# A change to a kernel

A Trainium2 kernel in Tile for eight cores. Each change is traced through the code before it is run; then its result is given, and at the end why.

## The inputs

From the reference program:

~~~python
D_MODEL = 2048
BATCH = 1
SEQ = 1024
DEPTH = 1
D_MIX = D_MODEL
D_HGRN = D_MIX // 2
D_GLA = D_MIX - D_HGRN
HGRN_DK = 128
HGRN_HEADS = D_HGRN // HGRN_DK
HGRN_DV = D_HGRN // HGRN_HEADS
GLA_HEADS = 4
GLA_DK_TOTAL = D_GLA // 2
GLA_DK = GLA_DK_TOTAL // GLA_HEADS
GLA_DV = D_GLA // GLA_HEADS
GLA_GATE_RANK = 16
GLA_GATE_TAU = 16.0
PLE_DIM = 256
CHUNK = 64
EPS = 1e-6
IN_SPLITS = [D_HGRN, D_HGRN, D_HGRN, D_HGRN,
             GLA_DK_TOTAL, GLA_DK_TOTAL, D_GLA, D_GLA,
             GLA_GATE_RANK]
D_IN = sum(IN_SPLITS)
kernel_name = "hgrn2_gla_parallel_heads_ple"
_drawn_inputs = setup_float32
def setup_float32(seed: int = 0) -> dict:
    key = jax.random.key(0)
    ks = jax.random.split(key, 16)
    f32 = jnp.float32
    nrm = lambda k, shape, s: (jax.random.normal(k, shape, f32) * s)
    gain = lambda k, shape: 1.0 + 0.02 * jax.random.normal(k, shape, f32)
    return {
        "x": jax.random.normal(ks[0], (BATCH, SEQ, D_MODEL), f32),
        "p": jax.random.normal(ks[1], (DEPTH, BATCH, SEQ, PLE_DIM), f32),
        "norm_mix_w": gain(ks[2], (DEPTH, D_MODEL)),
        "w_in": nrm(ks[3], (DEPTH, D_MODEL, D_IN), D_MODEL ** -0.5),
        "hgrn_lb": nrm(ks[4], (DEPTH + 1, D_HGRN), 0.1),
        "gla_gate_w2": nrm(ks[5], (DEPTH, GLA_GATE_RANK, GLA_DK_TOTAL), GLA_GATE_RANK ** -0.5),
        "gla_gate_b": nrm(ks[6], (DEPTH, GLA_DK_TOTAL), 0.01),
        "hgrn_norm_w": gain(ks[7], (DEPTH, D_HGRN)),
        "gla_norm_w": gain(ks[8], (DEPTH, D_GLA)),
        "w_out": nrm(ks[9], (DEPTH, D_MIX, D_MODEL), D_MIX ** -0.5),
        "ple_proj": nrm(ks[10], (DEPTH, PLE_DIM, D_MODEL), PLE_DIM ** -0.5),
        "ple_norm_w": gain(ks[11], (DEPTH, D_MODEL)),
        "ple_gate_norm_w": gain(ks[12], (DEPTH, D_MODEL)),
        "ple_gate_w": nrm(ks[13], (DEPTH, D_MODEL, D_MODEL), D_MODEL ** -0.5),
        "ple_gate_b": nrm(ks[14], (DEPTH, D_MODEL), 0.01),
        "final_norm_w": gain(ks[15], (D_MODEL,)),
    }
def setup_float32(seed=0):
    import zlib
    import numpy as np
    out = dict(_drawn_inputs(seed))
    spreads = {}
    factors = {'norm_mix_w': 3.28,
     'hgrn_lb': 8.0,
     'gla_gate_b': 30.002,
     'hgrn_norm_w': 86.989,
     'gla_norm_w': 91.462,
     'ple_norm_w': 200.0,
     'ple_gate_norm_w': 64.0,
     'ple_gate_b': 200.0,
     'final_norm_w': 20.712}
    for name, (base, spread) in spreads.items():
        noise = np.random.default_rng([zlib.crc32(name.encode()), seed]).standard_normal(out[name].shape)
        drawn = base * np.exp(spread * noise) if base else spread * noise
        out[name] = __import__('jax').numpy.asarray(drawn.astype(out[name].dtype))
    for name, factor in factors.items():
        out[name] = (out[name] * factor).astype(out[name].dtype)
    return out
def setup_inputs():
    return {k: jnp.asarray(v).astype(jnp.bfloat16) for k, v in setup_float32(0).items()}
~~~

## The kernel

This version passes the check below.

~~~python
import numpy as np
from concourse import bass, mybir
from concourse.libnrt import PhysicalAddress, get_dma_mask_from_physical, logical_to_physical_core_id
from concourse.kernels.custom_comms.operand import DstId, remote_transfer
BF = mybir.dt.bfloat16
F32 = mybir.dt.float32
U16 = mybir.dt.uint16
ACT = mybir.ActivationFunctionType
OP = mybir.AluOpType
AX = mybir.AxisListType
POOL = mybir.EngineType.Pool
SP = mybir.EngineType.SP
DVE = mybir.EngineType.DVE
PEE = mybir.EngineType.PE
RG = [list(range(8))]
D = 2048
KT = 16
EPS = 1e-6
SCALE = 128.0 ** -0.5
LEVELS = (2, 4, 8, 16, 32, 64)
T = 512
def input_shard_spec():
    return {}
def core_of(arm, r):
    pd = logical_to_physical_core_id(arm.logical - arm.logical % 8 + r, arm.node_id_4, trn_type="TRN2")
    return PhysicalAddress.from_phys(pd), get_dma_mask_from_physical(int(arm) % 128, pd)
def level_masks():
    j = np.arange(128)[:, None]
    i = np.arange(128)[None, :]
    ms = [((j // 2 == i // 2) & (j <= i))]
    for m in (2, 4, 8):
        ms.append((j // (2 * m) == i // (2 * m)) & (j % (2 * m) < m) & (i % (2 * m) >= m))
    return np.stack([m.astype(np.float32) for m in ms], 1)
def halves(t, m):
    v = t.rearrange("p (n two m) -> p n two m", two=2, m=m)
    return v[:, :, 0, :], v[:, :, 1, :]
def kernel(tc, ins, outs):
    nc = tc.nc
    V, S, G, PE = nc.vector, nc.scalar, nc.gpsimd, nc.tensor
    x, out, w_in = ins["x"][0], outs[0][0], ins["w_in"][0]
    pid = nc.partition_id()
    half = pid // 4
    hg = pid % 4
    with (
        tc.sbuf_pool(name="big", bufs=1) as big,
        tc.sbuf_pool(name="one", bufs=1) as one,
        tc.sbuf_pool(name="two", bufs=2) as two,
        tc.psum_pool(name="pacc", bufs=3) as pacc,
        tc.psum_pool(name="ptp", bufs=2) as ptp,
        tc.psum_pool(name="psc", bufs=3) as psc,
    ):
        def acc(shape=(128, 512), dt=F32):
            return pacc.tile(list(shape), dt, name="acc", tag="acc")
        def tps(shape, dt=BF):
            return ptp.tile(list(shape), dt, name="tp", tag="tp")
        def scb(shape=(128, 4, 128), dt=F32):
            return psc.tile(list(shape), dt, name="sc", tag="sc")
        WH, WG, GAT = 0, 32768, 32768 + 25088
        wh = big.tile([128, KT, 1024], BF, name="wh", offset=WH)
        wg = big.tile([128, KT, 784], BF, name="wg", offset=WG)
        xt = [big.tile([128, D], BF, name=f"xt{i}", offset=GAT + 4096 * i) for i in range(4)]
        xs = [big.tile([128, D], BF, name=f"xs{i}", offset=GAT + 16384 + 4096 * i) for i in range(2)]
        idf = big.tile([128, 128], F32, name="idf", offset=GAT + 24576)
        mkf = big.tile([128, 512], F32, name="mkf", offset=GAT + 25088)
        po = big.tile([128, 4, 256], BF, name="po", offset=GAT + 27136)
        scr = big.tile([128, D], BF, name="scr", offset=GAT + 29184)
        UT = GAT + 32896
        SL = UT + 16384
        uT = big.tile([128, KT, T], BF, name="uT", offset=UT)
        def wload(dst, col, n):
            nc.sync.dma_start(out=dst, in_=w_in[:, bass.ds(col, n)].rearrange("(k p) c -> p k c", p=128))
        def xload(i):
            nc.sync.dma_start(out=xt[i][:], in_=x[bass.ds(half * 512 + i * 128, 128), :])
        ident_d = nc.inline_tensor(np.eye(128, dtype=np.float32), name="ident_f32")
        masks_d = nc.inline_tensor(level_masks().reshape(128, 512), name="masks_f32")
        warm = one.tile([1, 8], F32, name="warm")
        V.memset(warm[:], 0.0)
        S.activation(out=warm[:], in_=warm[:], func=ACT.Silu)
        xload(0)
        nc.scalar.dma_start(out=idf[:], in_=ident_d[:, :])
        rows = one.tile([16, 2, 128], BF, name="rows")
        w2 = one.tile([16, 128], BF, name="w2")
        def row(i, n, ap):
            nc.sync.dma_start(out=rows[i:i + n, 1, :], in_=ap.rearrange("(a p) -> a p", p=128))
        nc.scalar.dma_start(out=rows[:, 0, :], in_=ins["norm_mix_w"][0].rearrange("(a p) -> a p", p=128))
        wload(wh[:, :, 0:256], hg * 256 + 2048, 256)
        xload(1)
        xload(2)
        xload(3)
        wload(wh[:, :, 512:768], hg * 256 + 1024, 256)
        wload(wh[:, :, 768:1024], hg * 256, 256)
        for a in range(2):
            row(4 + 2 * a, 2, ins["hgrn_lb"][a, bass.ds(hg * 256, 256)])
        row(8, 2, ins["hgrn_norm_w"][0, bass.ds(hg * 256, 256)])
        row(10, 2, ins["gla_norm_w"][0, bass.ds(hg * 256, 256)])
        row(12, 1, ins["gla_gate_b"][0, bass.ds(hg * 128, 128)])
        row(0, 4, ins["ple_gate_norm_w"][0, bass.ds(hg * 512, 512)])
        nc.sync.dma_start(out=w2[:], in_=ins["gla_gate_w2"][0, :, bass.ds(hg * 128, 128)])
        nc.sync.dma_start(out=mkf[:], in_=masks_d[:, :])
        wload(wg[:, :, 0:256], hg * 256 + 5120, 256)
        nc.sync.dma_start(out=wg[:, :, 256:272], in_=w_in[:, 7168:7184].rearrange("(k p) c -> p k c", p=128))
        wload(wg[:, :, 272:400], hg * 128 + 4608, 128)
        wload(wg[:, :, 400:528], hg * 128 + 4096, 128)
        wload(wh[:, :, 256:512], hg * 256 + 3072, 256)
        wload(wg[:, :, 528:784], hg * 256 + 6144, 256)
        nc.sync.dma_start(out=po[:], in_=ins["p"][0, 0, bass.ds(half * 512, 512), :].rearrange("(b p) c -> p b c", p=128))
        plw = one.tile([128, 2, 512], BF, name="plw")
        nc.sync.dma_start(out=plw[:], in_=ins["ple_proj"][0, :, bass.ds(hg * 512, 512)].rearrange("(k p) c -> p k c", p=128))
        pnw = one.tile([128, 512], BF, name="pnw")
        nc.sync.dma_start(out=pnw[:], in_=ins["ple_norm_w"][0:1, bass.ds(hg * 512, 512)].to_broadcast((128, 512)))
        mhalf = one.tile([128, 4], F32, name="mhalf")
        G.memset(mhalf[:], -0.5)
        def rsqrt_into(dst, src):
            G.tensor_tensor(out=dst, in0=src, in1=mhalf[:, 0:src.shape[1]], op=OP.pow)
        ident = one.tile([128, 128], BF, name="ident")
        V.tensor_copy(out=ident[:], in_=idf[:])
        prf = one.tile([128, 32], F32, name="prf")
        def params(i, n):
            prp = tps((128, 16))
            PE.transpose(prp[:, 0:n], rows[0:n, i, :], ident[0:n, 0:n])
            V.tensor_copy(out=prf[:, 16 * i:16 * i + n], in_=prp[:, 0:n])
        params(0, 16)
        nmw, pgw, gb1 = prf[:, 0:16], prf[:, 16:20], prf[:, 28:29]
        vH = one.tile([128, 4, 256], BF, name="vH")
        vG = one.tile([128, 4, 256], BF, name="vG")
        sz = one.tile([128, 4, 512], BF, name="sz")
        st = one.tile([128, 4, 4], F32, name="st")
        def token_proj(i, w, c, n):
            ps = acc((128, n))
            for k in range(KT):
                PE.matmul(ps[:], lhsT=uT[:, k, i * 128:(i + 1) * 128], rhs=w[:, k, c:c + n], start=(k == 0), stop=(k == KT - 1))
            return ps
        def make_u(i):
            s_ = st[:, i, :]
            S.activation(out=scr[:, 0:1024], in_=xt[i][:, 0:1024], func=ACT.Square, accum_out=s_[:, 0:1])
            if i == 0:
                V.scalar_tensor_tensor(out=scr[:, 1024:2048], in0=xt[i][:, 1024:2048], scalar=1.0, in1=xt[i][:, 1024:2048], op0=OP.mult, op1=OP.mult, accum_out=s_[:, 1:2])
            else:
                S.activation(out=scr[:, 1024:2048], in_=xt[i][:, 1024:2048], func=ACT.Square, accum_out=s_[:, 1:2])
            V.tensor_add(out=s_[:, 2:3], in0=s_[:, 0:1], in1=s_[:, 1:2])
            V.tensor_scalar(out=s_[:, 2:3], in0=s_[:, 2:3], scalar1=1.0 / D, scalar2=EPS, op0=OP.mult, op1=OP.add)
            rsqrt_into(s_[:, 3:4], s_[:, 2:3])
            V.tensor_scalar(out=xs[i % 2][:], in0=xt[i][:], scalar1=s_[:, 3:4], scalar2=None, op0=OP.mult)
            for q2 in range(2):
                tp = scb((128, 8, 128), BF)
                for a in range(8):
                    k = q2 * 8 + a
                    PE.transpose(tp[:, a, :], xs[i % 2][:, k * 128:(k + 1) * 128], ident[:])
                V.tensor_tensor(out=uT[:, q2 * 8:q2 * 8 + 8, i * 128:(i + 1) * 128], in0=tp[:], in1=nmw[:, q2 * 8:q2 * 8 + 8, None].to_broadcast((128, 8, 128)), op=OP.mult)
        with tc.manual_schedule(engines={DVE, POOL}):
            for i in range(4):
                make_u(i)
        for i in range(4):
            ps = token_proj(i, wh, 0, 256)
            S.copy(out=vH[:, i, :], in_=ps[:])
        params(1, 13)
        dl = one.tile([128, 2], F32, name="dl")
        V.tensor_sub(out=dl[:], in0=prf[:, 20:22], in1=prf[:, 22:24])
        lb = one.tile([128, 2], F32, name="lb")
        S.activation(out=lb[:], in_=dl[:], func=ACT.Tanh, scale=0.5)
        V.tensor_scalar(out=lb[:], in0=lb[:], scalar1=0.5, scalar2=0.5, op0=OP.mult, op1=OP.add)
        c0 = one.tile([128, 2], F32, name="c0")
        V.tensor_scalar(out=c0[:], in0=lb[:], scalar1=0.5, scalar2=0.5, op0=OP.mult, op1=OP.add)
        c1 = one.tile([128, 2], F32, name="c1")
        V.tensor_scalar(out=c1[:], in0=lb[:], scalar1=-0.5, scalar2=0.5, op0=OP.mult, op1=OP.add)
        c1n = one.tile([128, 2], F32, name="c1n")
        V.tensor_scalar(out=c1n[:], in0=lb[:], scalar1=0.5, scalar2=-0.5, op0=OP.mult, op1=OP.add)
        nws = one.tile([128, 4], F32, name="nws")
        V.tensor_scalar(out=nws[:, 0:2], in0=prf[:, 26:28], scalar1=SCALE, scalar2=None, op0=OP.mult)
        V.tensor_scalar(out=nws[:, 2:4], in0=prf[:, 24:26], scalar1=SCALE, scalar2=None, op0=OP.mult)
        mk = one.tile([128, 4, 128], U16, name="mk")
        G.tensor_copy(out=mk[:].rearrange("p a b -> p (a b)"), in_=mkf[:])
        Kz = [[one.tile([128, T], BF, name=f"kz{i}{j}") for j in range(2)] for i in range(2)]
        for a in Kz:
            for b in a:
                G.memset(b[:], 0.0)
        Ab = [one.tile([128, 4, 128], BF, name=f"Ab{i}") for i in range(3)]
        for a in Ab:
            G.memset(a[:], 0.0)
        Qi = [one.tile([128, T], BF, name=f"Qi{i}") for i in range(3)]
        Sl = big.tile([128, 4, 512], F32, name="Sl", offset=SL)
        Sb = one.tile([128, 3, 512], BF, name="Sb")
        Sf = [one.tile([128, 256], BF, name=f"Sf{i}") for i in range(2)]
        Sin = [one.tile([128, 256], BF, name=f"Sin{i}") for i in range(2)]
        for s_ in Sin:
            G.memset(s_[:], 0.0)
        Pc = one.tile([128, 3, 4], F32, name="Pc")
        OFF = (256, 384, 0)
        DV = (128, 128, 256)
        def t16(name, bufs=2):
            return two.tile([128, T], BF, name=name, tag=name, bufs=bufs)
        def t32(name, bufs=2):
            return two.tile([128, T], F32, name=name, tag=name, bufs=bufs)
        def feat_proj(w, c):
            ps = acc()
            for k in range(KT):
                PE.matmul(ps[:], lhsT=w[:, k, c:c + 128], rhs=uT[:, k, :], start=(k == 0), stop=(k == KT - 1))
            return ps
        def ladder(hd, q, k, F):
            kev, kod = Kz[hd % 2]
            R = t32("R")
            r = {}
            f0, f1 = halves(F[:], 1)
            r0, r1 = halves(R[:], 1)
            q0, q1 = halves(q[:], 1)
            k0, k1 = halves(k[:], 1)
            Q1 = t16("Q1")
            a0, a1 = halves(Q1[:], 1)
            G.memset(r1, 1.0)
            G.tensor_copy(out=halves(kev[:], 1)[0], in_=k0)
            G.tensor_copy(out=halves(kod[:], 1)[1], in_=k1)
            S.copy(out=a0, in_=q0)
            S.copy(out=r0, in_=f1)
            V.tensor_mul(out=a1, in0=q1, in1=f1)
            V.tensor_mul(out=f1, in0=f1, in1=f0)
            for m in LEVELS:
                X = t16(f"X{m}", 1 if m > 16 else 2)
                x0, x1 = halves(X[:], m)
                f0, f1 = halves(F[:], m)
                r0, r1 = halves(R[:], m)
                q0, q1 = halves(q[:], m)
                k0, k1 = halves(k[:], m)
                n = T // (2 * m)
                V.tensor_mul(out=x0, in0=k0, in1=r0)
                V.tensor_mul(out=x1, in0=q1, in1=f1)
                V.tensor_mul(out=r0, in0=r0, in1=f1[:, :, m - 1:m].to_broadcast((128, n, m)))
                V.tensor_mul(out=f1, in0=f1, in1=f0[:, :, m - 1:m].to_broadcast((128, n, m)))
                r[m] = X
            Ks = t16("Ks", 1)
            V.tensor_mul(out=Ks[:], in0=k[:], in1=R[:])
            V.tensor_mul(out=Qi[hd][:], in0=q[:], in1=F[:])
            V.tensor_copy(out=Pc[:, hd, 0:3], in_=F[:].rearrange("p (c t) -> p c t", t=128)[:, 0:3, 127])
            r.update(kev=kev, kod=kod, Q1=Q1, q=q, Ks=Ks, F=F)
            return r
        def state(hd, r):
            dv = DV[hd]
            v = (vH[:, :, 0:128], vH[:, :, 128:256], vG[:])[hd]
            o = OFF[hd]
            kp = tps((128, 4, 128))
            for c in range(4):
                PE.transpose(kp[:, c, :], r["Ks"][:, c * 128:(c + 1) * 128], ident[:])
            kT = two.tile([128, 4, 128], BF, name="kT", tag="kT", bufs=1)
            S.copy(out=kT[:], in_=kp[:])
            for c2 in range(0, 4, 512 // dv):
                sp = scb((128, 512 // dv, dv))
                for c in range(c2, c2 + 512 // dv):
                    PE.matmul(sp[:, c - c2, :], lhsT=kT[:, c, :], rhs=v[:, c, :], start=True, stop=True)
                for c in range(c2, c2 + 512 // dv):
                    if c == 0:
                        V.tensor_copy(out=Sl[:, 0, o:o + dv], in_=sp[:, 0, :])
                    else:
                        V.scalar_tensor_tensor(out=Sl[:, c, o:o + dv], in0=Sl[:, c - 1, o:o + dv], scalar=r["F"][:, c * 128 + 127:c * 128 + 128], in1=sp[:, c - c2, :], op0=OP.mult, op1=OP.add)
            S.copy(out=Sf[0][:, o - 256:o - 256 + dv] if hd < 2 else Sf[1][:], in_=Sl[:, 3, o:o + dv])
            for c in (1, 2):
                V.tensor_mul(out=Pc[:, hd, c:c + 1], in0=Pc[:, hd, c:c + 1], in1=Pc[:, hd, c - 1:c])
        def carry(hd):
            o, dv = OFF[hd], DV[hd]
            si = Sin[1][:] if hd == 2 else Sin[0][:, o - 256:o - 256 + dv]
            for c in range(3):
                V.scalar_tensor_tensor(out=Sb[:, c, o:o + dv], in0=si, scalar=Pc[:, hd, c:c + 1], in1=Sl[:, c, o:o + dv], op0=OP.mult, op1=OP.add)
        def scores(hd, r):
            A = Ab[hd]
            ch = [slice(c * 128, (c + 1) * 128) for c in range(4)]
            for i, m in enumerate((1, 2, 4, 8)):
                ps = scb()
                for c in range(4):
                    if m == 1:
                        PE.matmul(ps[:, c, :], lhsT=r["kev"][:, ch[c]], rhs=r["Q1"][:, ch[c]], start=True, stop=False)
                        PE.matmul(ps[:, c, :], lhsT=r["kod"][:, ch[c]], rhs=r["q"][:, ch[c]], start=False, stop=True)
                    else:
                        PE.matmul(ps[:, c, :], lhsT=r[m][:, ch[c]], rhs=r[m][:, ch[c]], start=True, stop=True)
                V.copy_predicated(out=A[:], mask=mk[:, i:i + 1, :].to_broadcast((128, 4, 128)), data=ps[:])
            for m in (16, 32, 64):
                ps = scb()
                for c in range(4):
                    PE.matmul(ps[:, c, :], lhsT=r[m][:, ch[c]], rhs=r[m][:, ch[c]], start=True, stop=True)
                for b in range(0, 128, 2 * m):
                    S.copy(out=A[b:b + m, :, b + m:b + 2 * m], in_=ps[b:b + m, :, b + m:b + 2 * m])
        raw, lad = {}, {}
        for hd in range(2):
            ps = feat_proj(wh, 512 + hd * 128)
            th = t32("R")
            S.activation(out=th[:], in_=ps[:], func=ACT.Tanh, scale=0.5)
            F = t32("F")
            V.tensor_scalar(out=F[:], in0=th[:], scalar1=c1[:, hd:hd + 1], scalar2=c0[:, hd:hd + 1], op0=OP.mult, op1=OP.add)
            k_ = t16("k")
            V.tensor_scalar(out=k_[:], in0=th[:], scalar1=c1n[:, hd:hd + 1], scalar2=c1[:, hd:hd + 1], op0=OP.mult, op1=OP.add)
            ps = feat_proj(wh, 768 + hd * 128)
            q_ = t16("q")
            S.activation(out=q_[:], in_=ps[:], func=ACT.Silu)
            raw[hd] = (q_, k_, F)
        lad[0] = ladder(0, *raw[0])
        glr = one.tile([128, 4, 16], BF, name="glr")
        for i in range(4):
            ps = token_proj(i, wg, 0, 272)
            S.copy(out=vG[:, i, :], in_=ps[:, 0:256])
            S.copy(out=glr[:, i, :], in_=ps[:, 256:272])
        glrT_p = tps((16, T))
        for i in range(4):
            PE.transpose(glrT_p[:, i * 128:(i + 1) * 128], glr[:, i, :], ident[:])
        glrT = one.tile([16, T], BF, name="glrT")
        S.copy(out=glrT[:], in_=glrT_p[:])
        Yb = [one.tile([128, 4, 512], BF, name=f"Yb{b}") for b in range(4)]
        Hb = [one.tile([128, 4, 516], U16, name=f"Hb{b}") for b in range(4)]
        Fs = [one.tile([128, 4, 2], U16, name=f"Fs{b}") for b in range(4)]
        gat = [big.tile([128, 8, 512], BF, name=f"gat{b}", offset=GAT + 8224 * b) for b in range(4)]
        lg = acc()
        PE.matmul(lg[:], lhsT=w2[:], rhs=glrT[:], start=True, stop=True)
        ab, mx, mn = [big.tile([128, T], F32, name=f"gt{i}", offset=GAT + 2048 * i) for i in range(3)]
        gb1n = one.tile([128, 1], F32, name="gb1n")
        V.tensor_scalar(out=gb1n[:], in0=gb1, scalar1=-1.0, scalar2=None, op0=OP.mult)
        S.activation(out=ab[:], in_=lg[:], func=ACT.Abs, bias=gb1)
        S.activation(out=mx[:], in_=lg[:], func=ACT.Relu, scale=-1.0, bias=gb1n[:])
        S.activation(out=ab[:], in_=ab[:], func=ACT.Exp, scale=-1.0)
        S.activation(out=ab[:], in_=ab[:], func=ACT.Ln, bias=1.0)
        G.tensor_tensor(out=mn[:], in0=mx[:], in1=ab[:], op=OP.add)
        gF = t32("F")
        S.activation(out=gF[:], in_=mn[:], func=ACT.Exp, scale=-1.0 / 16.0)
        pT_p = scb((128, 2, 512), BF)
        for a in range(2):
            for b in range(4):
                PE.transpose(pT_p[:, a, b * 128:(b + 1) * 128], po[:, b, a * 128:(a + 1) * 128], ident[:])
        pT = one.tile([128, 2, 512], BF, name="pT")
        S.copy(out=pT[:], in_=pT_p[:])
        with tc.collective(replica_groups=RG, shared_outs=[t[:] for t in (*Sin, *Yb, *Hb, *Fs, *gat)], sems=18) as cc:
            def send_state(i):
                for arm in tc.SwitchCoreId([POOL], n=512):
                    me = arm.logical % 8
                    if me < 4:
                        pa, m = core_of(arm, me + 4)
                        cc.remote_dma(Sin[i][:], Sf[i][:], remote_sem=cc.sems[i], pid=pa.pnc, routing_id=pa.rid, dma_engine_mask=m)
                    else:
                        cc.wait_entry_barrier(synchronizes=[])
                        cc.wait_inc(cc.sems[i], 8, acquire=[Sin[i][:]])
            def share(sem, src, dst):
                for arm in tc.SwitchCoreId([POOL], n=512):
                    me = arm.logical % 8
                    tr = []
                    for d in range(4):
                        pa, m = core_of(arm, me - me % 4 + d)
                        assert m == 0xFFFF
                        tr.append(remote_transfer(dst_ids=[DstId(rid=pa.rid, pnc=pa.pnc)], dma_engine_mask=0xF << (4 * d),
                                                  remote_sem=cc.sems[sem].sem, src=src[:], dst=dst[:, me % 4, :]))
                    cc.remote_dma_fused(tr)
                cc.wait_inc(cc.sems[sem], 16, acquire=[dst[:]])
            def z_proj(i, w, c, o):
                ps = token_proj(i, w, c, 256)
                S.activation(out=sz[:, i, o:o + 256], in_=ps[:], func=ACT.Silu)
            state(0, lad[0])
            scores(0, lad[0])
            lad[1] = ladder(1, *raw[1])
            ps_k = feat_proj(wg, 272)
            gk = t16("k")
            S.copy(out=gk[:], in_=ps_k[:])
            ps_q = feat_proj(wg, 400)
            gq = t16("q")
            S.copy(out=gq[:], in_=ps_q[:])
            state(1, lad[1])
            send_state(0)
            scores(1, lad[1])
            lad[2] = ladder(2, gq, gk, gF)
            for hd in range(2):
                carry(hd)
            for i in range(4):
                z_proj(i, wh, 256, 256)
            z_proj(0, wg, 528, 0)
            z_proj(1, wg, 528, 0)
            state(2, lad[2])
            send_state(1)
            scores(2, lad[2])
            z_proj(2, wg, 528, 0)
            z_proj(3, wg, 528, 0)
            carry(2)
            wo = big.tile([128, KT, 512], BF, name="wo", offset=WH)
            gw = big.tile([128, KT, 512], BF, name="gw", offset=WH + 16384)
            nc.sync.dma_start(out=wo[:], in_=ins["w_out"][0, :, bass.ds(hg * 512, 512)].rearrange("(k p) c -> p k c", p=128))
            nc.sync.dma_start(out=gw[:], in_=ins["ple_gate_w"][0, :, bass.ds(hg * 512, 512)].rearrange("(k p) c -> p k c", p=128))
            wg_at = [WG]
            ut_at = [UT]
            def late(at, shape, dt, name):
                n = int(np.prod(shape[1:])) * (4 if dt == F32 else 2)
                t = big.tile(list(shape), dt, name=name, offset=at[0])
                at[0] += (n + 31) // 32 * 32
                return t
            rot = {}
            def spin(name, dt=BF, n=512):
                if name not in rot:
                    rot[name] = [0, [late(wg_at, (128, n), dt, f"{name}{i}") for i in range(2)]]
                r_ = rot[name]
                r_[0] += 1
                return r_[1][r_[0] % 2]
            xq = late(wg_at, (128, 4, 512), BF, "xq")
            nc.sync.dma_start(out=xq[:], in_=x[bass.ds(half * 512, 512), bass.ds(hg * 512, 512)].rearrange("(b p) c -> p b c", p=128))
            gbb = late(ut_at, (128, 512), BF, "gbb")
            nc.sync.dma_start(out=gbb[:], in_=ins["ple_gate_b"][0:1, bass.ds(hg * 512, 512)].to_broadcast((128, 512)))
            fnw = late(ut_at, (128, 512), BF, "fnw")
            nc.sync.dma_start(out=fnw[:], in_=ins["final_norm_w"][bass.ds(hg * 512, 512)].rearrange("(a d) -> a d", a=1).to_broadcast((128, 512)))
            Hm = [late(ut_at, (128, 516), U16, f"Hm{b}") for b in range(4)]
            er = late(wg_at, (128, 4, 512), BF, "er")
            def e_batch(b):
                ps = acc()
                for a in range(2):
                    PE.matmul(ps[:], lhsT=pT[:, a, b * 128:(b + 1) * 128], rhs=plw[:, a, :], start=(a == 0), stop=(a == 1))
                sq = spin("sq")
                S.activation(out=sq[:], in_=ps[:], func=ACT.Square, accum_out=Hm[b][:, 514:516].bitcast(F32))
                V.tensor_mul(out=er[:, b, :], in0=ps[:], in1=pnw[:])
            def readout(b):
                o = scb((128, 512))
                bs = slice(b * 128, (b + 1) * 128)
                for n, hd in enumerate((2, 0, 1)):
                    os_ = slice(OFF[hd], OFF[hd] + DV[hd])
                    v = (vH[:, b, 0:128], vH[:, b, 128:256], vG[:, b, :])[hd]
                    if b == 0:
                        s_prev = Sin[1][:] if hd == 2 else Sin[0][:, OFF[hd] - 256:OFF[hd] - 256 + DV[hd]]
                    else:
                        s_prev = Sb[:, b - 1, os_]
                    PE.matmul(o[:, os_], lhsT=Ab[hd][:, b, :], rhs=v, start=(n == 0), stop=False, skip_group_check=True)
                    PE.matmul(o[:, os_], lhsT=Qi[hd][:, bs], rhs=s_prev, start=False, stop=True, skip_group_check=True)
                ss = two.tile([128, 4], F32, name="ss", tag="ss")
                sq = spin("sq")
                for hd in range(3):
                    os_ = slice(OFF[hd], OFF[hd] + DV[hd])
                    S.activation(out=sq[:, os_], in_=o[:, os_], func=ACT.Square, scale=SCALE / DV[hd] ** 0.5, accum_out=ss[:, hd:hd + 1])
                V.tensor_scalar(out=ss[:, 0:3], in0=ss[:, 0:3], scalar1=EPS, scalar2=None, op0=OP.add)
                rs = two.tile([128, 4], F32, name="rs", tag="rs")
                rsqrt_into(rs[:, 0:3], ss[:, 0:3])
                y = spin("y")
                for hd in range(3):
                    os_ = slice(OFF[hd], OFF[hd] + DV[hd])
                    V.scalar_tensor_tensor(out=y[:, os_], in0=o[:, os_], scalar=rs[:, hd:hd + 1], in1=sz[:, b, os_], op0=OP.mult, op1=OP.mult)
                tp = tps((128, 4, 128))
                for j in range(4):
                    PE.transpose(tp[:, j, :], y[:, j * 128:(j + 1) * 128], ident[:])
                ym = spin("ym")
                V.tensor_tensor(out=ym[:].rearrange("p (j t) -> p j t", j=4), in0=tp[:], in1=nws[:, :, None].to_broadcast((128, 4, 128)), op=OP.mult)
                share(2 + b, ym, Yb[b])
            readout(0)
            e_batch(0)
            e_batch(1)
            readout(1)
            e_batch(2)
            readout(2)
            e_batch(3)
            readout(3)
            hf = [big.tile([128, 512], F32, name=f"hf{b}", offset=SL + 2048 * b) for b in range(4)]
            def w_out(b):
                ps = acc()
                for s in range(4):
                    for j in range(4):
                        k = 8 + 2 * s + j if j < 2 else 2 * s + j - 2
                        PE.matmul(ps[:], lhsT=Yb[b][:, s, j * 128:(j + 1) * 128], rhs=wo[:, k, :], start=(s + j == 0), stop=(s + j == 6))
                V.tensor_add(out=hf[b][:], in0=ps[:], in1=xq[:, b, :])
            def share_h(b):
                hb = spin("hb")
                V.tensor_copy(out=hb[:], in_=hf[b][:])
                sq = spin("sq")
                S.activation(out=sq[:], in_=hf[b][:], func=ACT.Square, accum_out=Hm[b][:, 512:514].bitcast(F32))
                tp = tps((128, 4, 128))
                for j in range(4):
                    PE.transpose(tp[:, j, :], hb[:, j * 128:(j + 1) * 128], ident[:])
                V.tensor_tensor(out=Hm[b][:, 0:512].bitcast(BF).rearrange("p (j t) -> p j t", j=4), in0=tp[:], in1=pgw[:, :, None].to_broadcast((128, 4, 128)), op=OP.mult)
                share(6 + b, Hm[b], Hb[b])
            def gate(b):
                sm = two.tile([128, 4], F32, name="sm", tag="sm")
                sums = Hb[b][:].rearrange("p s f -> p (s f)").bitcast(F32).rearrange("p (s f) -> p f s", s=4)[:, 256:258, :]
                V.reduce_sum(out=sm[:, 0:2], in_=sums, axis=AX.X)
                V.tensor_scalar(out=sm[:, 0:2], in0=sm[:, 0:2], scalar1=1.0 / D, scalar2=EPS, op0=OP.mult, op1=OP.add)
                rsqrt_into(sm[:, 2:4], sm[:, 0:2])
                e2 = spin("e2")
                V.tensor_scalar(out=e2[:], in0=er[:, b, :], scalar1=sm[:, 3:4], scalar2=0.5, op0=OP.mult, op1=OP.mult)
                ps = acc()
                for s in range(4):
                    for j in range(4):
                        PE.matmul(ps[:], lhsT=Hb[b][:, s, j * 128:(j + 1) * 128].bitcast(BF), rhs=gw[:, 4 * s + j, :], start=(s + j == 0), stop=(s + j == 6))
                return sm, e2, ps
            def gate_out(b, sm, e2, ps):
                lgt = spin("lgt", F32)
                V.scalar_tensor_tensor(out=lgt[:], in0=ps[:], scalar=sm[:, 2:3], in1=gbb[:], op0=OP.mult, op1=OP.add)
                S.activation(out=lgt[:], in_=lgt[:], func=ACT.Tanh, scale=0.5)
                V.scalar_tensor_tensor(out=lgt[:], in0=lgt[:], scalar=1.0, in1=e2[:], op0=OP.add, op1=OP.mult)
                V.tensor_add(out=hf[b][:], in0=hf[b][:], in1=lgt[:])
                fm = two.tile([128, 2], U16, name="fm", tag="fm")
                sq = spin("sq")
                S.activation(out=sq[:], in_=hf[b][:], func=ACT.Square, accum_out=fm[:].bitcast(F32))
                share(10 + b, fm, Fs[b])
            def finish(b):
                fs = two.tile([128, 2], F32, name="fs", tag="fs")
                V.reduce_sum(out=fs[:, 0:1], in_=Fs[b][:].rearrange("p s f -> p (s f)").bitcast(F32), axis=AX.X)
                V.tensor_scalar(out=fs[:, 0:1], in0=fs[:, 0:1], scalar1=1.0 / D, scalar2=EPS, op0=OP.mult, op1=OP.add)
                rsqrt_into(fs[:, 1:2], fs[:, 0:1])
                om = spin("om")
                V.scalar_tensor_tensor(out=om[:], in0=hf[b][:], scalar=fs[:, 1:2], in1=fnw[:], op0=OP.mult, op1=OP.mult)
                for arm in tc.SwitchCoreId([POOL, SP], n=512):
                    me = arm.logical % 8
                    pa, m = core_of(arm, 0)
                    cc.remote_dma(gat[b][:, me, :], om[:], remote_sem=cc.sems[14 + b], pid=pa.pnc, routing_id=pa.rid, dma_engine_mask=m)
                    if me == 0:
                        cc.wait_inc(cc.sems[14 + b], 4 * 16 + 4 * 8, acquire=[gat[b][:]])
                        for q in range(2):
                            nc.sync.dma_start(out=out[512 * q + 128 * b:512 * q + 128 * b + 128, :].rearrange("p (r f) -> p r f", f=512), in_=gat[b][:, 4 * q:4 * q + 4, :])
            w_out(0)
            w_out(1)
            share_h(0)
            w_out(2)
            share_h(1)
            w_out(3)
            share_h(2)
            g = gate(0)
            share_h(3)
            for b in range(4):
                gate_out(b, *g)
                if b < 3:
                    g = gate(b + 1)
                finish(b)
~~~

## The check

Each version is built for the chip and then run in the instruction-level simulator with its race detector on. The run must end, and the outputs must be finite and agree with the reference within bounds. A version can fail by a data race, a semaphore race, a deadlock, NaN or inf, wrong values, a read of memory that it has not written, or a refusal by the build. The simulator fills memory that was never written with NaN and refuses most reads of bytes that still belong to an earlier tile. Tile gives a tile its slot at its first write; tiles of one tag take their slots in the order in which the code first writes them, while other ready work may be reordered; a deadlock over slots is found when the kernel is built.

## Change 1, to the kernel above

~~~diff
--- before.py
+++ after.py
@@ -63,8 +63,8 @@
         idf = big.tile([128, 128], F32, name="idf", offset=GAT + 24576)
         mkf = big.tile([128, 512], F32, name="mkf", offset=GAT + 25088)
         po = big.tile([128, 4, 256], BF, name="po", offset=GAT + 27136)
-        scr = big.tile([128, D], BF, name="scr", offset=GAT + 29184)
-        UT = GAT + 32896
+        scr = big.tile([128, 1024], BF, name="scr", offset=GAT + 29184)
+        UT = GAT + 32768
         SL = UT + 16384
         uT = big.tile([128, KT, T], BF, name="uT", offset=UT)
         def wload(dst, col, n):
@@ -132,11 +132,11 @@
             return ps
         def make_u(i):
             s_ = st[:, i, :]
-            S.activation(out=scr[:, 0:1024], in_=xt[i][:, 0:1024], func=ACT.Square, accum_out=s_[:, 0:1])
+            S.activation(out=scr[:], in_=xt[i][:, 0:1024], func=ACT.Square, accum_out=s_[:, 0:1])
             if i == 0:
-                V.scalar_tensor_tensor(out=scr[:, 1024:2048], in0=xt[i][:, 1024:2048], scalar=1.0, in1=xt[i][:, 1024:2048], op0=OP.mult, op1=OP.mult, accum_out=s_[:, 1:2])
+                V.scalar_tensor_tensor(out=xs[1][:, 0:1024], in0=xt[i][:, 1024:2048], scalar=1.0, in1=xt[i][:, 1024:2048], op0=OP.mult, op1=OP.mult, accum_out=s_[:, 1:2])
             else:
-                S.activation(out=scr[:, 1024:2048], in_=xt[i][:, 1024:2048], func=ACT.Square, accum_out=s_[:, 1:2])
+                S.activation(out=scr[:], in_=xt[i][:, 1024:2048], func=ACT.Square, accum_out=s_[:, 1:2])
             V.tensor_add(out=s_[:, 2:3], in0=s_[:, 0:1], in1=s_[:, 1:2])
             V.tensor_scalar(out=s_[:, 2:3], in0=s_[:, 2:3], scalar1=1.0 / D, scalar2=EPS, op0=OP.mult, op1=OP.add)
             rsqrt_into(s_[:, 3:4], s_[:, 2:3])
~~~

### Trace

1. The diff by hunk.
 - `scr` shrinks from `[128, D]` to `[128, 1024]` BF (4096 to 2048 bytes), still at GAT+29184.
 - `UT` moves from GAT+32896 to GAT+32768. `uT`, `SL` (hence `Sl`, `hf`) and every `late(ut_at, ...)` tile move down 128 bytes.
 - In `make_u`, the first Square writes `scr[:]`. For i=0 the VectorE square writes `xs[1][:, 0:1024]`. For i=1..3 the second Square writes `scr[:]` again.

2. `scr`: bytes GAT+29184 to GAT+31232. Both Squares write [128, 1024] from a [128, 1024] input, so shapes agree. Nobody reads `scr`; only `accum_out` matters. The two Squares for i=1..3 are a write after write on one tile on ScalarE, whose queue the Trainium skill (PSUM page) calls strict FIFO, and Tile tracks the pair as well. Closed.

3. `xs[1]` as scratch at i=0. Does the square destroy a value still wanted? At i=0 the real scaled tile is `xs[0]`, from `xs[i % 2]`. `xs[1]` is next written in full by `V.tensor_scalar(out=xs[i % 2][:], ...)` at i=1, and only then transposed. Both writers are VectorE, with the dependency tracked on the same tile. At i=3 `xs[1]` is rewritten after the transposes of i=1, as before. Operands are SBUF bf16 with no partition offset. `s_[:, 1:2]` is still written before `V.tensor_add`. Closed.

4. `UT` against its lower neighbours. `scr` ends at GAT+31232, `po` at GAT+29184, and `xt`, `xs`, `idf` and `mkf` lie lower still. Another family in this region is `gat[b]` at GAT+8224*b, each 8*512*2 = 8192 bytes:
 - gat[0]: 0 to 8192
 - gat[1]: 8224 to 16416
 - gat[2]: 16448 to 24640
 - gat[3]: 24672 to 32864
 The old `UT` of 32896 lies above 32864. The new 32768 does not: `gat[3]` covers the first 96 bytes of `uT`. In `gat[3]` these are elements 464..511 of row 7; in `uT` they are k=0, tokens 0..47.

5. Who else occupies those bytes? `ut_at = [UT]`, and the first tile from it is `gbb`, 1024 bytes at UT. So `gbb` elements 0..47 also lie inside `gat[3]`. `fnw` starts at UT+1024 and is clear. The upper side is consistent: `SL` is still UT+16384, so `uT` ends exactly where `Sl` begins. The four `Hm` tiles end at 2048 + 4*1056 = 6272, below `SL`.

6. Lifetimes of the three tenants.
 - `uT` is read before the collective and inside it: `feat_proj(wg, 272)`, `feat_proj(wg, 400)`, and every `z_proj` through `z_proj(3, wg, 528, 0)`.
 - `gat[3]` is listed in `shared_outs` of `tc.collective(...)`. Peers may write it once the entry barrier is passed, so the core must own its bytes from entry. It is used until the `wait_inc(cc.sems[14 + b], ...)` and output DMAs of `finish(3)`.
 - `gbb` is loaded inside the collective and read by all four `gate_out` calls.

7. Can these lifetimes be ordered? `gat[3]` needs `uT` released, which follows the last `z_proj`. That alone might only delay entry, since those matmuls need no remote data. Then `gbb` must take its bytes from `gat[3]`, whose release follows its last access in `finish(3)`. `finish(3)` sends `om`, computed from `hf[3]` after `gate_out(3)`, which reads `in1=gbb[:]`. So `gbb` waits for `gat[3]`, `gat[3]` for `finish(3)`, and `finish(3)` for `gbb`. This is a cycle over slots that no reordering opens.

8. Might ownership of `gat[3]` begin only at the send or `wait_inc` in `finish(3)`? Then local order would be `uT`, `gbb`, `gat[3]`, without a cycle. But core 7 writes row 7 of core 0's `gat[3]` after its own `finish(3)`, which needs `Fs[3]` only from cores 4..7. Nothing orders that write after core 0's `gate_out(3)` read of `gbb`, so a race would remain. The body of `tc.collective` is not printed, but `wait_entry_barrier` and the listing of buffers at entry support ownership from entry.

9. Forecast. The smaller `scr` and the borrowed `xs[1]` are sound. The fault is the 96-byte overlap of `gat[3]` with `uT` and `gbb`. Under ownership from entry, the slot cycle through `gbb` holds on every schedule and is met when the kernel is built, ahead of any run. A race on core 0 ranks second, should ownership begin later. The expected failure is a deadlock over slots.

Verdict before the run: it deadlocks (chance of passing: 4 in 100).

### Result

The version deadlocked.

~~~text
concourse.bass_interp.DeadlockException: Deadlock detected!
Tile sm_8834 (needed by I-8835, InstTensorReduce from kernel.py::466) is waiting for a slot of tag 'sm' (without tag= or offset=, a tile's tag is its name) of pool 'two' (bufs=2); all of that tag's slots are held by sm_6512, sm_7580.
Tile gbb_2685 (needed by I-2686, InstDMACopy from kernel.py::395) is waiting for a slot of tag 'offset=90624 bytes=1024 bufs=1 align_bytes=32' of pool 'big' (bufs=1); live tiles on the bytes of that tag's free slots: gat3_627.
Tile acc_10091 (needed by I-10092, InstMatmult from kernel.py::474) is waiting for a slot of tag 'acc' (without tag= or offset=, a tile's tag is its name) of pool 'pacc' (bufs=3); all of that tag's slots are held by acc_6519, acc_7585, acc_8839.
If the tiles on a line above must be live at the same time, raise bufs= for their tag or give some of them another tag.
If tiles on the same bytes must be live at the same time, give one of them other bytes, for example with offset= or a larger ring window.
Core 0, ins I-2688, InstDMACopy from kernel.py::397 deadlocked waiting for instruction I-2686, InstDMACopy from kernel.py::395 to start in instruction I-2688
Core 0, ins I-7060, InstTensorScalarPtr from kernel.py::478 deadlocked waiting for instruction I-2686, InstDMACopy from kernel.py::395 to complete in instruction I-7060
Core 0, ins I-7061, InstActivation from kernel.py::479 deadlocked waiting for instruction I-7060, InstTensorScalarPtr from kernel.py::478 to complete in instruction I-7061
Core 0, ins I-7062, InstTensorScalarPtr from kernel.py::480 deadlocked waiting for instruction I-7061, InstActivation from kernel.py::479 to complete in instruction I-7062
Core 0, ins I-7063, InstTensorTensor from kernel.py::481 deadlocked waiting for instruction I-7062, InstTensorScalarPtr from kernel.py::480 to complete in instruction I-7063
[cut]
~~~

## Trying a fix

Steps 4 to 7 found it: `gbb_2685`, the DMA I-2686, lacks offset 90624, which is GAT 57856 plus 32768, because `gat3_627` is live there. A repair must end `gat[3]` by 32768; packing the four 8192-byte tiles at stride 8192 does, and keeps the lowered `UT`.

~~~diff
--- before.py
+++ after.py
@@ -304,5 +304,5 @@
         Hb = [one.tile([128, 4, 516], U16, name=f"Hb{b}") for b in range(4)]
         Fs = [one.tile([128, 4, 2], U16, name=f"Fs{b}") for b in range(4)]
-        gat = [big.tile([128, 8, 512], BF, name=f"gat{b}", offset=GAT + 8224 * b) for b in range(4)]
+        gat = [big.tile([128, 8, 512], BF, name=f"gat{b}", offset=GAT + 8192 * b) for b in range(4)]
         lg = acc()
         PE.matmul(lg[:], lhsT=w2[:], rhs=glrT[:], start=True, stop=True)
~~~

The four `gat` tiles then fill GAT to GAT+32768 without overlap, and `uT` and `gbb` start exactly there, so the cycle is gone. The offsets stay multiples of 32. The tiles still cover only early tenants such as `xt`, `scr` and `gt`, finished before they are needed. The new risk is an unstated need for the dropped 32-byte gaps, or a fault hidden behind the build; `xt` tiles already abut, so it looks small. Chance of passing: 92 in 100.

The patched version passed the check.

The run confirms that with `gat[3]` ending at `UT` the build and the check go through; the patched version was not run on a chip. The patch cures the overlap and gives up only the 32-byte gaps between the `gat` tiles. "A repair must end `gat[3]` by 32768" is too strong: `UT = GAT + 32864` would also make them disjoint, at the price of 96 of the 128 bytes gained.

## Why change 1 failed

The rule that decides the case comes from the code and the message: two tiles on the same bytes cannot be live together, so a tile must not wait for bytes whose holder is freed only by work that reads that tile. The starting kernel was protected by `UT = GAT + 32896`, 32 bytes above the end of `gat[3]`.

The build stops while the instructions are being ordered, so no program exists and nothing reaches a chip.

The trace in hindsight. The forecast before the run was right. Step 4 decided it with the 96-byte overlap, and step 7 with the cycle through `gbb`; both hold. The `Hm` tiles of step 5, each padded from 1032 to 1056 bytes, do end at UT+6272. Step 8 rested on the unprinted body of `tc.collective`; the result settles that `gat[3]` was already live when `gbb` needed its bytes. The race ranked second in step 9 was not run; the patched version does not have it, since `gat[3]` and `gbb` are disjoint there.

To carry over. When a base offset is lowered after shrinking one tile, recompute the end of every other tile family laid out below it, including padded strides such as `8224 * b`. For any tile placed by offset, above all a long-lived one such as those in `shared_outs`, check whether a later tile on its bytes feeds the work that must finish before it is released.
